# A change to a kernel

A Trainium2 kernel in raw Bass. Each change is traced through the code before it is run; then its result is given, and at the end why.

## The inputs

From the reference program:

~~~python
D_MODEL = 2048
BATCH = 1
SEQ = 256
DEPTH = 1
D_RNN = 2048
RNN_BLOCKS = 16
RNN_BLOCK_W = D_RNN // RNN_BLOCKS
CONV_W = 4
LRU_C = 8.0
HEAD_DIM = 128
HEADS_PER_GROUP = 8
DILATED_GROUPS = ((128, 1), (512, 4), (2048, 16))
N_GROUPS = len(DILATED_GROUPS)
N_ATTN_HEADS = N_GROUPS * HEADS_PER_GROUP
D_QKV = N_ATTN_HEADS * HEAD_DIM
D_ATTN_OUT = HEADS_PER_GROUP * HEAD_DIM
ATTN_BLOCK = 128
ROPE_THETA = 500000.0
ROT_DIM = HEAD_DIM // 4
NORM_EPS = 1e-6
SPLIT_SIZES = (D_RNN, D_RNN, D_QKV, D_QKV, D_QKV, D_ATTN_OUT, D_MODEL, D_MODEL)
D_IN_TOTAL = 2 * D_RNN + 3 * D_QKV + D_ATTN_OUT + 2 * D_MODEL
DEPTH_2 = 2
CHUNK = 64
Q_BLOCK = 128
EPS = 1e-6
N_BRANCH = 3
BRANCH_WIDTH = D_MODEL // 2
A_NOPE = 128
A_ROPE = 64
A_V = 128
A_HEADS = BRANCH_WIDTH // A_V
A_Q_RANK = D_MODEL // 4
A_KV_RANK = D_MODEL // 8
A_ROPE_THETA = 10000.0
B_DK = 64
B_DV = 128
B_HEADS = BRANCH_WIDTH // B_DV
B_ROT = B_DK // 4
B_ROPE_THETA = 500000.0
C_DH = 128
C_LEFT_CHUNKS = 8
def setup_inputs(seed=0):
    out = dict(first_inputs(seed))
    for name, value in second_inputs(seed + 1).items():
        if name != "x":
            out[name + "_2"] = value
    return out
def setup_inputs(seed=0):
    import zlib
    import numpy as np
    out = dict(_drawn_inputs(seed))
    spreads = {}
    factors = {'b_rg': 8.0,
     'b_ig': 8.0,
     'ln_post_g': 3.62,
     'g_pre_2': 6.128,
     'a_g_cq_2': 8.0,
     'a_g_ckv_2': 8.0,
     'a_g_q_2': 8.0,
     'a_g_k_2': 8.0,
     'b_g_q_2': 8.0,
     'b_g_k_2': 8.0,
     'b_lam_2': 3.01,
     'b_g_sub_2': 8.0,
     'c_g_q_2': 8.0,
     'c_g_k_2': 8.0,
     'c_rel_bias_2': 6.784}
    for name, (base, spread) in spreads.items():
        noise = np.random.default_rng([zlib.crc32(name.encode()), seed]).standard_normal(out[name].shape)
        drawn = base * np.exp(spread * noise) if base else spread * noise
        out[name] = jnp.asarray(drawn.astype(out[name].dtype))
    for name, factor in factors.items():
        out[name] = (out[name] * factor).astype(out[name].dtype)
    return out
~~~

## The kernel

This version passes the check below. Parts that the changes do not touch are left out, as marked.

~~~python
from contextlib import ExitStack
import numpy as np
import concourse.bass as bass
from concourse import mybir
F32 = mybir.dt.float32
F32R = mybir.dt.float32r
ALU = mybir.AluOpType
ACT = mybir.ActivationFunctionType
AX = mybir.AxisListType
P = 128
S = 256
D = 2048
NT = D // P
UC = 2048
CH = 256
NCH = D // CH
# ... lines 17 to 20 left out
RNN_X, RNN_G, QKV, D_QKV = 0, 2048, 4096, 3072
Q1, K1, V1 = QKV, QKV + D_QKV, QKV + 2 * D_QKV
Z1 = QKV + 3 * D_QKV
G_RNN, G_ATT = Z1 + 1024, Z1 + 1024 + D
D_IN1 = G_ATT + D
A_CQ, A_CKV, A_KR, A_Z = 0, 512, 768, 832
B_Q = A_Z + 1024
B_K, B_V, B_Z = B_Q + 1024, B_Q + 2048, B_Q + 3072
C_Q = B_Q + 4096
C_K, C_V, C_Z = C_Q + 1024, C_Q + 2048, C_Q + 3072
GATE = C_Q + 4096
D_IN2 = GATE + 3 * D
V_PRE, V_CW, V_CB, V_BR, V_BI, V_LAM, V_POST, N_V1 = 0, 16, 80, 96, 112, 128, 144, 160
W_PRE, W_CQ, W_CKV, W_AQN, W_AQR, W_AKN, W_AKR = 0, 16, 20, 22, 23, 24, 25
W_BQ, W_BK, W_BS, W_QC, W_KC, W_LI, W_1LI, N_V2 = 26, 27, 28, 29, 30, 31, 32, 33
ROT_HALF = {"1": 16, "B": 8}
T_C, T_S, T_R, T_M, N_TAB = 0, 256, 512, 640, 640 + 1152
T_RG = T_M + 384
def events(text):
    out = []
    for word in text.split():
        what = word.rstrip("0123456789-")
        first, _, last = word[len(what):].partition("-")
        out += [(what, j) for j in range(int(first or 0), int(last or first or 0) + 1)]
    return out
# ... lines 46 to 64 stand in the diff
SIDE = {
    "RX": {4: AGAIN, 10: FIRST | FIFTH, 11: FIRST | FIFTH, 12: FIRST},
# ... lines 67 to 74 stand in the diff
SCALE = {"1": 128 ** -0.5, "A": 192 ** -0.5, "B": 64 ** -0.5, "C": 128 ** -0.5}
UNITS = {"1": 24, "A": 6, "B": 12, "C": 12}
def units(kind):
    return UNITS[kind]
def chunk_of_unit(kind):
    if kind == "A":
        return {0: [0], 2: [1, 2], 3: [3], 5: [4]}
    return {j: [j // 2] for j in range(1, units(kind), 2)}
CHUNKS = {"1": 12, "A": 5, "B": 6, "C": 6}
U_RX, U_RG, U_GR, U_YR, U_P1 = 0, 16, 32, 48, 64
C_RX, C_RG, C_GR, C_YR, C_P1 = 0, 8, 16, 24, 32
U_YA = U_P1 + PAIRS * units("1")
C_YA = C_P1 + PAIRS * CHUNKS["1"]
U_WO, C_WO = U_YA + 8, C_YA + 8
U_L, C_L = U_WO + 16, C_WO + 8
LU = {"A": 16}
LC = {"A": 8}
LU_BR, LC_BR = {}, {}
for _k, _n in (("A", "B"), ("B", "C"), ("C", None)):
    LU_BR[_k] = LU[_k] + PAIRS * units(_k)
    LC_BR[_k] = LC[_k] + PAIRS * CHUNKS[_k]
    if _n:
        LU[_n], LC[_n] = LU_BR[_k] + 8, LC_BR[_k] + 8
LU_WO, LC_WO = LU_BR["C"] + 8, LC_BR["C"] + 8
LU_N, LC_N = LU_WO + 16, LC_WO + 8
PI = {"A": 0, "B": 1, "C": 2}
# ... lines 101 to 112 left out
    def done(self, ins):
        ins.then_inc(self.sem, 1)
        self.n += 1
        self.eng.wait_ge(self.sem, self.base + self.n)
# ... lines 117 to 124 left out
def build(nc, xT, w_in, w_gate, w_rnn, w_att, w_o, w_in2, w_uq, w_ukv, w_br, w_out2,
          vec1, vec2, blam, consts, tabs, bias_c, outT):
    ctx = ExitStack()
    with ctx:
# ... lines 129 to 134 left out
        hT = sb("hT", NT * 512, F32R)
        uT = sb("uT", NT * 512, F32R)
        xres = sb("xres", NT * S)
        with nc.sbuf_tensor("mix_r", [P, 10 * S], F32R) as mix_r:
            sq_a = [mix_r[:, 5 * S * h:5 * S * h + 5 * S].rearrange("p (t n) -> p t n", n=S) for h in range(2)]
        mix = sb("mix", NT * S)
        gat = sb("gat", NT * S)
# ... lines 142 to 148 left out
        pg = ctx.enter_context(nc.psum_tensor("pg", [P, 4 * 512], F32))
# ... lines 150 to 157 left out
        g3 = gat[:, :].rearrange("p (t n) -> p t n", n=S)
        cr = corr[:, :].rearrange("p (s t n) -> p s t n", s=2, n=S)
        pg3 = pg[:, :].rearrange("p (b n) -> p b n", n=512)
# ... lines 161 to 170 left out
        sums_of_r = {"B": u3[:, 15, P:2 * P], "C": u3[:, 15, 0:P]}
# ... lines 172 to 192 left out
        hi_done, lo_done, half_done = sem("hi_done"), sem("lo_done"), sem("half_done")
        corr_copied, evac_done = sem("corr_copied"), sem("evac_done")
        bank_done, bank_copied, bank_stored = sem("bank_done"), sem("bank_copied"), sem("bank_stored")
        act_steps, dve_steps = sem("act_steps"), sem("dve_steps")
# ... lines 197 to 223 left out
        def schedule(text):
            slots = {c: [] for c in range(2 * NCH)}
            for c, steps in enumerate(text.split("|")):
# ... lines 227 to 231 left out
        rec_dve = schedule("conv0 || conv1 | e0 ix0 | conv2 | b0 scan0 e1 ix1 | conv3 | ix2 | e2 b1 scan1 | "
                           "ix3 b2 scan2 | e3 | b3 scan3 | out0 out1 | out2 lo0 | out3 lo1 | lo2 lo3")
# ... lines 234 to 250 left out
        def transposed(kind, e):
            if kind == "1":
                return pa3[:, 0:3, 0:SM], pt_1.rearrange("p (m n) -> p m n", m=3)
            if kind == "B" or e == 0:
# ... lines 255 to 269 left out
        def _(sp):
# ... lines 271 to 319 left out
            with sp.Fori(0, PAIRS) as p:
                u = U_P1 + p * units("1")
                for part, base in enumerate((Q1, K1, V1)):
# ... lines 323 to 337 left out
            product(w_o, 0, U_WO)
            for l in range(2):
# ... lines 340 to 352 left out
                for c, col in enumerate(cols):
# ... lines 354 to 374 left out
                for kind, q0 in (("B", B_Q), ("C", C_Q)):
                    if kind == "B":
                        sp.wait_ge(u_ready, 2 * (PAIRS + 12 * l + 4))
                        sp.dma_start(tab[:, :], tabs[2]).then_inc(tab_landed, 16)
                    with sp.Fori(0, PAIRS) as p:
                        u = ul + LU[kind] + p * units(kind)
                        for part in range(4):
                            for j in range(2):
                                wide2(u + 2 * part + j, j, q0 + 1024 * part + p * CH, 1024 * j)
                            if part == 2 and kind == "C":
# ... lines 385 to 396 left out
            for c in range(NCH - 1):
                sp.wait_ge(evac_done, C_L + 2 * LC_N - NCH + c + 3)
                sp.dma_start(x_out[:, 2 * c:2 * c + 2, :], x3[:, 2 * c:2 * c + 2, :]).then_inc(out_stored, 16)
            sp.wait_ge(bank_stored, 1)
            sp.dma_start(x_out[:, NT - 2, :], x3[:, NT - 2, :]).then_inc(out_stored, 16)
            sp.wait_ge(evac_done, C_L + 2 * LC_N + 2)
            sp.dma_start(x_out[:, NT - 1, :], x3[:, NT - 1, :]).then_inc(out_stored, 16)
            sp.wait_ge(out_stored, 16 * (NCH + 1))
        @block.tensor
        def _(pe):
# ... lines 407 to 428 left out
            def feature_major(b, subs, wh, wl, op, ks, start, stop, base, side):
                return in_order(
                    ks, subs, side,
                    lambda k, s: mm(pg3[:, b + s, :], wh[k - base][:, s * P:s * P + P], op[:, k, :], start and k == ks[0], False),
                    lambda k, s: mm(pg3[:, b + s, S:], wl[k - base][:, s * P:s * P + P], op[:, k, 0:S], False,
                                    stop and k == ks[-1]))
            def token_major(b, hiw, both, op, ks, start, stop, base, side):
                return in_order(
                    ks, 2, side,
                    lambda k, s: mm(pg3[:, b + s, :], op[:, k, s * P:s * P + P], both[k - base], start and k == ks[0], False),
                    lambda k, s: mm(pg3[:, b + s, S:], op[:, k, S + s * P:S + s * P + P], hiw[k - base], False,
# ... lines 440 to 450 left out
            def opening(u0, c0, tiles_ready, first_parts, weights_parts=None, summed=None):
                for q in range(4):
                    wh, wl = split_view(q % 2, CH)
                    for h in range(2):
                        if weights_parts is None or (q, h) != (0, 0):
                            pe.wait_ge(lo_done, 2 * (u0 + q) + h + 5)
                        if q == 0:
                            pe.wait_ge(evac_done, c0 + h + 1)
                        parts = [range(4 * q, 4 * q + 2), range(4 * q + 2, 4 * q + 4)] if q or h else first_parts
                        for n, ks in enumerate(parts):
# ... lines 461 to 464 left out
                            ins = feature_major(2 * h, 2, wh, wl, u3, ks, q == 0 and n == 0, q == 3 and n == len(parts) - 1,
                                                4 * q - 4 * h, FIRST)
                        ins.then_inc(half_done, 1)
                        if summed is not None and (q, h) == (3, 0):
                            summed()
            def unit(u, j, c, cj, op, first, last, form="f", subs=2, ready=None, halves=(0, 1), first_parts=None, side=()):
                base = 0 if first else 8
                if form == "k":
                    base, first, last = 0, True, True
# ... lines 474 to 476 left out
                for h in halves:
                    pe.wait_ge(lo_done, 2 * u + h + 5)
                    if first and h == 0 and c is not None:
                        pe.wait_ge(evac_done, c + 1)
                    start, stop = first and h == 0, last and h == 1
# ... lines 482 to 484 left out
                    for n, ks in enumerate(parts):
# ... lines 486 to 494 left out
                    ins.then_inc(half_done, 1)
            def product(u0, c0, op, ready, by_bank=False):
                for j in range(2):
                    for k in range(2):
                        unit(u0 + 2 * j + k, k, c0 + j, j, op, k == 0, k == 1,
                             ready=(lambda ks: ready(ks[0] // 4)) if j == 0 else None,
                             side=FIRST | FIFTH if j == 0 else ())
# ... lines 502 to 511 left out
            def last_unit_by_bank(u, op):
                wh, wl = split_view(1, CH)
                pe.wait_ge(lo_done, 2 * u + 6)
                for s in range(2):
                    col = slice(s * P, s * P + P)
                    for k in range(8, 16):
                        mm(pg3[:, 2 + s, :], wh[k - 8][:, col], op[:, k, :], False, False)
                        ins = mm(pg3[:, 2 + s, S:], wl[k - 8][:, col], op[:, k, 0:S], False, k == 15)
                    if s == 0:
                        ins.then_inc(bank_done, 1)
                ins.then_inc(half_done, 2)
# ... lines 523 to 572 left out
            def squares_sum(kind, l):
                pe.wait_ge(ones_ready, l + 1)
                if kind == "A":
                    for h in range(2):
                        mm(pa3[:, 2, 0:S], sums_of_r["B"], sq_a[h][:, 2, :], h == 0, h == 1)
                for b in range(2):
                    for h in range(2):
                        part = sq_a[h][:, 3 * b:3 * b + 2, :].rearrange("p t n -> p (t n)") if kind == "A" else \
                            u3[:, 8 + 2 * h + b, :]
                        ins = mm(pa3[:, b, :], sums_of_r["B" if kind == "B" else "C"], part, h == 0, h == 1)
# ... lines 583 to 600 left out
            def scores(kind, e):
                blocks = [(m, tq) for m in range(MAPS[kind]) for tq in (0, 1)]
                if kind == "B":
                    blocks = [(0, 1), (1, 1), (0, 0), (1, 0)]
                for m, tq in blocks:
# ... lines 606 to 608 left out
                    else:
                        h = slice(64 * m, 64 * m + 64) if kind == "B" else slice(0, P)
# ... lines 611 to 614 left out
            def transposes(kind, e):
                sc, (out, _) = score_cols(kind, e), transposed(kind, e)
                for m in range(3 if kind == "1" else 1):
                    for b, col in enumerate((S, 0, P)):
# ... lines 619 to 635 left out
            def queries(b, u):
                wh, wl = apart_view(0, 768)
                for out, a in ((pg3[:, b, 0:S], 0), (pg3[:, b, S:], P), (pg3[:, b + 1, 0:S], 2 * P)):
# ... lines 639 to 641 left out
                ins.then_inc(half_done, 2)
            def keys_and_values(b, u):
                wh, wl = apart_view(0, 512)
                for e in range(2):
                    for k in range(2):
                        w = [x[k][:, S * e:S * e + P] for x in (wh, wl)]
                        ins = three_terms(pg3[:, b, e * S:e * S + S], *w, u3[:, 12 + k, 0:S], u3[:, 12 + k, S:], k == 0, k == 1)
                ins.then_inc(a_part, 1)
                vh, vl = ([x.rearrange("p (e n) -> p e n", e=2)[:, :, P:S] for x in w] for w in (wh, wl))
                for t in range(2):
                    for k in range(2):
                        xh, xl = (u3[:, 12 + k, a + t * P:a + t * P + P] for a in (0, S))
                        ins = three_terms(pg3[:, b + 1, t * S:t * S + S], xh, xl, vh[k], vl[k], k == 0, k == 1)
                ins.then_inc(half_done, 2)
            def pair(kind, l, p, u, c, bank=0):
# ... lines 657 to 661 left out
                for what, j in EVENTS[kind]:
                    if kind == "A" and what in "uh":
                        n, halves = (j, (0, 1)) if what == "u" else (j // 2, (j % 2,))
                        near, far = bank, 2 - bank
                        if n == 0:
                            pe.wait_ge(a_ready, l + 1)
                            pe.wait_ge(lo_done, 2 * u + 6)
                            pe.wait_ge(evac_done, c + 1)
                            queries(near, u)
                        elif n == 2:
                            pe.wait_ge(lo_done, 2 * (u + 2) + 6)
                            pe.wait_ge(evac_done, c + 3)
                            keys_and_values(near, u)
                        else:
                            cc, at = (3, far) if n < 4 else (4, near)
                            if n in (1, 4) and 0 in halves:
                                pe.wait_ge(evac_done, c + (2 if n == 1 else 5))
# ... lines 679 to 686 left out
                    elif what == "norm":
                        pe.wait_ge(sq_ready, pi - 4 + 1)
                        squares_sum(kind, l)
                    elif what == "rot":
                        pe.wait_ge(rope_gain, l + 1)
                        pe.wait_ge(evac_done, c + 3)
# ... lines 693 to 701 left out
                    elif what == "t":
                        pe.wait_ge(probs_ready, 2 * pi + j + 1)
                        if j and kind == "B":
# ... lines 705 to 715 left out
            half_product(U_YA, C_YA, 2 * PAIRS, (FIRST, FIRST))
            product(U_WO, C_WO, h3, lambda q: pe.wait_ge(mix_ready, 1 + q), by_bank=True)
            post_sum()
            for l in range(2):
# ... lines 720 to 739 left out
                for kind in "ABC":
# ... lines 741 to 744 left out
                            pair(kind, l, p, ul + LU[kind] + p * units(kind), cl_ + LC[kind] + p * CHUNKS[kind], 2 * n)
                    half_product(ul + LU_BR[kind], cl_ + LC_BR[kind], 2 * (PAIRS + 12 * l + 4 * PI[kind] + PAIRS),
                                 {"A": (FIRST, ()), "B": ((), ()), "C": (FIRST, FIRST)}[kind])
                product(ul + LU_WO, cl_ + LC_WO, h3, lambda q: pe.wait_ge(mix_ready, 4 * l + 5 + q),
                        by_bank=l == 1)
        @block.scalar
        def _(act):
            steps = Steps(act, act_steps)
            rope_keys_passed = [0]
            def hi_rope_keys(u, j, l):
                for h in range(2):
                    act.wait_ge(half_done, 2 * u + h - 3)
                    act.wait_ge(kr_landed[j][h], 32 * (l + 1))
                    nc.scalar.activation(part(j, 0, h, 0, 512), kr_raw[:, j, h, :], ACT.Copy).then_inc(hi_done, 1)
            def hi(u0, j, halves=(0, 1), n=UC // 2):
                landed = 8 * u0 + 16 * (j // 2 + 1 - rope_keys_passed[0])
                for h in halves:
                    if not (isinstance(u0, int) and u0 + j < 2):
                        act.wait_ge(half_done, 2 * (u0 + j) + h - 3)
                    act.wait_ge(raw_landed[j % 2][h], landed)
                    a = h * UC // 2
                    nc.scalar.activation(part(j, 0, h, 0, n), raw[:, bass.ds(j % 2 * UC + a, n)], ACT.Copy)\
                        .then_inc(hi_done, 1)
            def copy_corr(u_last, c, cj, n=2, skipped=0, halves=2):
                act.wait_ge(half_done, 2 * u_last + halves)
                act.wait_ge(evac_done, c + 1)
# ... lines 771 to 778 stand in the diff
                nc.scalar.activation(cr[:, 1, 1, :], pg3[:, 3, S:], ACT.Copy).then_inc(corr_copied, 1)
            def product(u0, c0, gates=None):
                with act.Fori(0, NCH // 2) as i:
                    if gates is not None:
                        gate_sigmoid(i, c0, gates)
                    for j in range(2):
                        hi(u0 + 4 * i, 2 * j + 2)
                        copy_corr(u0 + 4 * i + 2 * j + 1, c0 + 2 * i + j, j)
                        hi(u0 + 4 * i, 2 * j + 3)
            def half_product(u0, c0, g0, last):
                gate_sigmoid(0, c0, g3)
                for i in range(NCH // 2):
                    for j in range(2):
                        copy_corr(u0 + 2 * i + j, c0 + 2 * i + j, j)
                        hi(u0 + 2 * i, j + 2)
                        if j == 0 and i < NCH // 2 - 1:
                            gate_sigmoid(i + 1, c0, g3)
                    if last:
                        act.wait_ge(merged, g0 + 2 * i + 2)
                        nc.scalar.activation(h3[:, bass.ds(4 * i, 4), 0:S], m3[:, bass.ds(4 * i, 4), :], ACT.Copy)\
                            .then_inc(mix_hi, 1)
            def exp_table():
                act.preload_act_table_set("natural_log_exp_and_others")
            def rsqrt(out, mean, scale, sem_=None):
                steps.done(nc.scalar.activation(out, mean, ACT.Ln, bias=eps, scale=scale))
# ... lines 804 to 821 left out
            def gate_sigmoid(i, c0, gates):
                act.wait_ge(evac_done, c0 + 2)
                gt = gates[:, bass.ds(4 * i, 4), :]
                nc.scalar.activation(gt, gt, ACT.Sigmoid).then_inc(g_sig, 1)
            def recurrence(step, q):
                r, i, _, mq = rec(q)
                if step == "tap":
                    xc = rec(q)[2]
                    act.wait_ge(evac_done, C_RG + 2)
# ... lines 831 to 865 left out
                elif step == "gs":
                    act.wait_ge(evac_done, C_RG + 2 * q + 2 + 2)
                    act.wait_ge(rc_scan, q // 2 + 2)
                    nc.scalar.activation(rec_gate[q], g3[:, quarters[q], :], ACT.Sigmoid).then_inc(rc_gs, 1)
# ... lines 870 to 887 left out
            for n, tiles in enumerate(RX_TILES):
                act.wait_ge(x_landed[n - 1] if n else x_first, 16)
                gained(u3, x3, v1[:, V_PRE:V_PRE + NT], tiles).then_inc(hp_hi, 1)
# ... lines 891 to 899 left out
                if n:
                    squares(g3, n - 1)
            opening_end(U_RX, C_RX, 0)
            for c in range(2, NCH):
# ... lines 904 to 906 left out
                if c in (2, 3, 4):
                    split_h(0, g3, {2: (0,), 3: (1, 2), 4: (3,)}[c])
# ... lines 909 to 920 left out
            def exponentials(kind, e, hd):
                nmax, lsum, _ = head_stats(kind, e)
                act.wait_ge(max_ready, hd + 1)
                for n, part in enumerate(softmax_parts(kind, e)):
# ... lines 925 to 930 left out
            def z_sigmoid(z, zt, evacuated, times=1):
                act.preload_act_table(ACT.Sigmoid)
                act.wait_ge(evac_done, evacuated)
                nc.scalar.activation(zt, z, ACT.Sigmoid).then_inc(z_sig, times)
                exp_table()
            def pair(kind, l, p, u, c, bank=0):
                pi = pi_of(kind, l, p)
                ends = chunk_of_unit(kind)
                for what, j in ACT_EVENTS[kind]:
# ... lines 940 to 945 left out
                    elif what == "q":
                        act.wait_ge(evac_done, c + 3 + j)
# ... lines 948 to 951 left out
                    elif what in "uh":
# ... lines 953 to 956 left out
                        if kind in "BC" and j == 3 and what == "u":
                            hi(u, 5, (0,))
                            act.wait_ge(evac_done, c + 2 + 2)
# ... lines 960 to 968 left out
                    elif what == "norm":
# ... lines 970 to 972 left out
                        rsqrt(nt3[:, 5:9, :], pa[:, 0:1024].rearrange("p (t n) -> p t n", n=S),
                              1.0 / (64 if kind == "B" else P), r_ready)
                    elif what == "s":
                        exponentials(kind, j, hd)
                    elif what == "t":
                        act.wait_ge(tr_done, hd + 1)
                        if j and kind in "1B":
                            act.wait_ge(pv_done, 2 * pi + 1)
                        src, dst = transposed(kind, j)
                        nc.scalar.activation(dst, src, ACT.Copy).then_inc(pt_ready, 1)
                    elif what == "p" and kind == "B":
                        act.wait_ge(pv_done, hd + 1)
                        nc.scalar.activation(nt3[:, 2 + 2 * j, :], weighted(kind, j), ACT.Square).then_inc(osq_ready, 1)
                    elif what == "p":
                        split_o(kind, p, j, hd)
                    elif what == "n":
                        act.wait_ge(on_done, n_of(l, p) + j + 1)
                        rsqrt(nt3[:, 3 + 2 * j, :], pa3[:, j, 0:S], 1.0 / P, or_ready)
                    elif what == "o":
                        split_o(kind, p, j, hd)
            with act.Fori(0, PAIRS) as p:
                pair("1", 0, p, U_P1 + p * units("1"), C_P1 + p * CHUNKS["1"])
            act.preload_act_table(ACT.Sigmoid)
            half_product(U_YA, C_YA, G_YA, True)
            exp_table()
            post = v1[:, V_POST:V_POST + NT]
            for c in range(NCH):
                hi(U_WO + 2 * c, 2)
                if c < NCH - 1:
                    copy_corr(U_WO + 2 * c + 1, C_WO + c, c)
# ... lines 1003 to 1009 stand in the diff
            gained(m3, g3, post, tiles_of(NCH - 1)).then_inc(y_scaled, 1)
            act.wait_ge(vec_landed, 32)
            pre = v2[:, W_PRE:W_PRE + NT]
            for n, tiles in enumerate(FIRST_TILES):
                act.wait_ge(x_ready, n + 1)
                gained(u3, x3, pre, tiles).then_inc(hp_hi, 1)
                if n == 2:
                    hi(U_L, 1, (1,))
                if n > 1:
                    squares(m3, n - 2)
            for l in range(2):
                ul, cl_ = U_L + l * LU_N, C_L + l * LC_N
                for c in range(8):
                    for j in range(2):
                        if c == 2:
                            hi_rope_keys(ul + 6 + j, j, l)
                        else:
                            hi(ul, 2 * c + j + 2)
                        if j == 0:
                            if c == 1 - l:
                                norm_scale(2 + l)
                            copy_corr(ul + 2 * c + 1, cl_ + c, c, 1 if c == 3 else 2)
                    if c == 2:
                        rope_keys_passed[0] += 1
                    if c in (1, 2):
                        split_h(1 + l, g3, (2 * c - 2, 2 * c - 1))
                    if c == 3:
                        act.wait_ge(lam_prod, l + 1)
                        nc.scalar.activation(lam2, lam2, ACT.Exp).then_inc(lam_exp, 1)
                        act.wait_ge(evac_done, cl_ + 4 + 2)
                        nc.scalar.activation(m3[:, 6:12, :], m3[:, 0:6, :], ACT.Square)
                        nc.scalar.activation(m3[:, 12, :], kr, ACT.Square).then_inc(a_sq, 1)
                    if c == 5:
                        act.wait_ge(a_sum, l + 1)
                        rsqrt(nt3[:, 0, :], pa3[:, 0, 0:S], 1.0 / 512)
                        rsqrt(nt3[:, 1, :], pa3[:, 0, S:], 1.0 / 256)
                        rsqrt(nt3[:, 2, :], pa3[:, 1, 0:S], 1.0 / 64, a_rs)
                        act.wait_ge(a_val, l + 1)
                        nc.scalar.activation(u3[:, 8:14, 0:S], m3[:, 6:12, :], ACT.Copy).then_inc(a_hi, 1)
                        nc.scalar.activation(u3[:, 15, 0:S], cst[:, P:3 * P], ACT.Copy).then_inc(ones_ready, 1)
                z_sigmoid(z3[:, 0:8, :], g3[:, 8:16, :], cl_ + LC["A"] + 2, PAIRS)
                for kind in "ABC":
                    turns = 2 if kind == "A" else 1
                    with act.Fori(0, PAIRS // turns) as i:
                        mark = steps.loop(i, ACT_PAIR_STEPS[kind] * turns)
                        for n in range(turns):
                            p = i * turns + n
                            pair(kind, l, p, ul + LU[kind] + p * units(kind), cl_ + LC[kind] + p * CHUNKS[kind], 2 * n)
                    steps.end(mark, PAIRS // turns)
                    act.preload_act_table(ACT.Sigmoid)
                    half_product(ul + LU_BR[kind], cl_ + LC_BR[kind], G_L + l * G_N + NCH * PI[kind], kind == "C")
                    exp_table()
                uo, co = ul + LU_WO, cl_ + LC_WO
                if l == 0:
                    act.wait_ge(vec_landed, 48)
# ... lines 1065 to 1075 stand in the diff
                        gained(u3, x3, v2[:, W_PRE:W_PRE + NT], tiles_of(c)).then_inc(hp_hi, 1)
        @block.vector
        def _(dve):
            steps = Steps(dve, dve_steps)
            tt, stt = nc.vector.tensor_tensor, nc.vector.scalar_tensor_tensor
            def lo_rope_keys(u, j):
                for h in range(2):
                    dve.wait_ge(hi_done, 2 * u + h + 1)
                    tt(part(j, 1, h, 0, 512), kr_raw[:, j, h, :], part(j, 0, h, 0, 512).bitcast(F32),
                       ALU.subtract).then_inc(lo_done, 1)
            def lo(u0, j, halves=(0, 1), n=UC // 2):
                for h in halves:
                    dve.wait_ge(hi_done, 2 * (u0 + j) + h + 1)
                    a = h * UC // 2
                    tt(part(j, 1, h, 0, n), raw[:, bass.ds(j % 2 * UC + a, n)], part(j, 0, h, 0, n).bitcast(F32),
                       ALU.subtract).then_inc(lo_done, 1)
            def join(c, cj, out, n=2):
# ... lines 1093 to 1101 stand in the diff
            def store(c, cj, out, n=2):
                join(c, cj, out, n).then_inc(evac_done, 1)
            def product(u0, c0, dest):
                with dve.Fori(0, NCH // 2) as i:
                    for j in range(2):
                        lo(u0 + 4 * i, 2 * j + 2)
                        store(c0 + 2 * i + j, j, dest[:, bass.ds(4 * i + 2 * j, 2), :])
                        lo(u0 + 4 * i, 2 * j + 3)
            def gated(i, j, c0, gates, gate, first):
                c, tiles, t = c0 + 2 * i + j, bass.ds(4 * i + 2 * j, 2), sums_of(j)
                store(c, j, t)
                dve.wait_ge(evac_done, c + 3)
                if j == 0:
                    dve.wait_ge(g_sig, 4 * gates + i + 1)
                gt, mt = gate[:, tiles, :], m3[:, tiles, :]
                if first:
                    tt(mt, t, gt, ALU.mult).then_inc(merged, 1)
                else:
                    steps.done(tt(t, t, gt, ALU.mult))
                    tt(mt, mt, t, ALU.add).then_inc(merged, 1)
            def gated_half_product(u0, c0, gates, first):
                with dve.Fori(0, NCH // 2) as i:
                    mark = steps.loop(i, 0 if first else 2)
                    for j in range(2):
                        gated(i, j, c0, gates, g3, first)
                        lo(u0 + 2 * i, j + 2)
                steps.end(mark, NCH // 2)
            def mixed_half_product(u0, c0, gates, splits):
# ... lines 1130 to 1133 left out
                for i in range(NCH // 2):
                    for j in range(2):
                        gated(i, j, c0, gates, g3, False)
# ... lines 1137 to 1140 left out
            def chunk_squares(c, x):
                dve.wait_ge(evac_done, c + 3)
# ... lines 1143 to 1145 left out
            def add_squares(n):
                dve.wait_ge(n_sum, n)
                tt(sq_sum, sq_sum, sq_new, ALU.add).then_inc(n_sum, 1)
# ... lines 1149 to 1162 left out
            def sum_quarter(k, sq, q):
                dve.wait_ge(n_sq, 4 * k + q + 1)
                steps.done(tt(sq[:, quarters[0], :], sq[:, quarters[0], :], sq[:, quarters[q], :], ALU.add))
            def sum_rest(sq):
                steps.done(tt(sq_new, sq[:, 0:2, :], sq[:, 2:4, :], ALU.add))
                tt(sq_new[:, 0, :], sq_new[:, 0, :], sq_new[:, 1, :], ALU.add).then_inc(n_sum, 1)
# ... lines 1169 to 1175 left out
            def sum_squares(k, sq, u):
# ... lines 1177 to 1179 left out
                steps.done(tt(sq_new, sq[:, 0:2, :], sq[:, 2:4, :], ALU.add))
                tt(sq_new[:, 0, :], sq_new[:, 0, :], sq_new[:, 1, :], ALU.add).then_inc(n_sum, 1)
                lo(u, 3, (1,))
                lo(u, 4)
            def scaled_store(c, cj, out, n=2):
                steps.done(join(c, cj, out, n))
                tt(out, out, over(scale, n), ALU.mult).then_inc(evac_done, 1)
            def over(table, n):
                return table.unsqueeze(1).broadcast_to([table.shape[0], n, S])
            def decay():
# ... lines 1190 to 1194 left out
                steps.done(nc.vector.tensor_scalar(s, y, 2.0, None, ALU.add))
# ... lines 1196 to 1198 left out
                steps.done(nc.vector.tensor_scalar(q, s2, 1.0 / 17, 1.0 / 15, ALU.mult, ALU.add))
                for k in (13, 11, 9, 7, 5, 3, 1):
                    steps.done(tt(q, q, s2, ALU.mult))
                    steps.done(nc.vector.tensor_scalar(q, q, 1.0 / k, None, ALU.add))
                steps.done(tt(q, q, s, ALU.mult))
                steps.done(nc.vector.tensor_scalar(sp_t[0], sp_t[0], 0.0, None, ALU.max))
                steps.done(stt(q, q, 2.0, sp_t[0], ALU.mult, ALU.add))
                nc.vector.tensor_scalar(cl, q, -LRU_C, None, ALU.mult)
                nc.vector.tensor_scalar(ncl, q, LRU_C, None, ALU.mult).then_inc(sp_done, 1)
            def convolution(q):
                _, _, xc, mq = rec(q)
                dve.wait_ge(rc_tap, q + 1)
                for back in (1, 2, 3):
                    for k in range(4):
                        w = V_CW + 16 * (3 - back) + 4 * q + k
                        ins = stt(xc[:, k, back:S], mq[:, k, 0:S - back], v1[:, w:w + 1], xc[:, k, back:S],
                                  ALU.mult, ALU.add)
# ... lines 1216 to 1218 left out
            def recurrence(step, q):
# ... lines 1220 to 1222 left out
                elif step == "e":
                    dve.wait_ge(rc_a2, q + 1)
                    stt(mq, rec_a2, 1.0, mq, ALU.add, ALU.mult).then_inc(rc_e, 1)
# ... lines 1226 to 1232 left out
                elif step == "scan":
                    for k in range(4):
                        ins = nc.vector.tensor_tensor_scan(mq[:, k, :], r[:, k, :], i[:, k, :], 0.0, ALU.mult, ALU.add)
                    ins.then_inc(rc_scan, 1)
                elif step == "out":
                    gq = g3[:, quarters[q], :]
# ... lines 1239 to 1247 left out
            nc.vector.memset(lam2, 0.0).then_inc(evac_done, 2)
            nc.vector.memset(lam, 0.0)
            dve.wait_ge(vec_landed, 16)
            pre1 = v1[:, V_PRE:V_PRE + NT]
            for n, tiles in enumerate(RX_TILES):
# ... lines 1253 to 1261 left out
                else:
                    lo(U_RX, n - 1)
                    sum_quarter(0, g3, n - 1)
            sum_rest(g3)
            opening_end(U_RX, C_RX, 1, m3)
            for q in range(2):
                normed_tiles(g3, pre1, q)
            for c in range(2, NCH):
# ... lines 1270 to 1276 left out
                if c == 2:
                    for q in range(2, 4):
                        normed_tiles(g3, pre1, q)
                if c in (2, 3, 4):
                    for q in {2: (0,), 3: (1, 2), 4: (3,)}[c]:
                        h_lo(0, g3, q)
                if c == 6:
                    decay()
            for c in range(2 * NCH):
# ... lines 1286 to 1290 left out
                dest, t = (g3 if c < NCH else x3), 2 * (c % NCH)
# ... lines 1292 to 1300 left out
            def rotate(x, partner, tmp, n, semaphore):
# ... lines 1302 to 1304 left out
                tt(x, x, tmp, ALU.add).then_inc(semaphore, 1)
# ... lines 1306 to 1311 left out
            def maxima(kind, e, hd):
# ... lines 1313 to 1315 left out
                if e and kind in "1B":
                    dve.wait_ge(tr_done, hd)
                m0 = T_M + (SM * e if kind == "C" else 0)
                steps.done(stt(sc.rearrange("p (m n) -> p m n", m=nm), pa3[:, bank:bank + nm, 0:SM], SCALE[kind],
                               tab[:, m0:m0 + SM * nm].rearrange("p (m n) -> p m n", m=nm), ALU.mult, ALU.add))
                nmax, _, _ = head_stats(kind, e)
                for n, part in enumerate(softmax_parts(kind, e)):
# ... lines 1323 to 1325 left out
            def probabilities(kind, e, hd):
# ... lines 1327 to 1331 left out
                if kind == "B":
# ... lines 1333 to 1338 left out
                else:
                    for n, part in enumerate(parts):
                        ins = nc.vector.tensor_scalar(part, part, rsum[:, n:n + 1], None, ALU.mult)
                ins.then_inc(probs_ready, 1)
            def target(kind, p, cc):
                if kind == "1":
# ... lines 1345 to 1350 left out
                    return g3[:, bass.ds(4 * p + 2 * (cc - 10), 2), :]
                if kind == "A":
                    return g3[:, bass.ds(4 * p + 2 * (cc - 3), 2), :]
# ... lines 1354 to 1356 left out
                return g3[:, bass.ds(4 * p + 2 * (cc - 4), 2), :]
# ... lines 1358 to 1364 left out
            def pair(kind, l, p, u, c, bank=0):
                pi = pi_of(kind, l, p)
                ends = chunk_of_unit(kind)
                for what, j in DVE_EVENTS[kind]:
                    hd = 2 * pi + j
                    if kind == "A" and what in "uh":
                        n, halves = (j, (0, 1)) if what == "u" else (j // 2, (j % 2,))
                        both = [pg3[:, b, :].rearrange("p (t n) -> p t n", n=S) for b in (bank, bank + 1)]
                        if n == 0:
                            dve.wait_ge(half_done, 2 * u + 2)
                            nc.vector.tensor_copy(qk_l[:, 0:2, :], both[0])
                            nc.vector.tensor_copy(qk_l[:, 2:3, :], both[1][:, 0:1, :]).then_inc(evac_done, 1)
                        elif n == 2:
                            dve.wait_ge(a_part, 4 * l + p + 1)
                            nc.vector.tensor_copy(qk_l[:, 3:5, :], both[0]).then_inc(evac_done, 1)
                            dve.wait_ge(half_done, 2 * (u + 2) + 2)
                            nc.vector.tensor_copy(v_l, both[1]).then_inc(evac_done, 1)
                            squares_lo(4 * l + p, 1).then_inc(sq_ready, 1)
                            gate_z(z3[:, bass.ds(2 * p, 2), :], g3[:, bass.ds(2 * p + 8, 2), :], PAIRS + 12 * l + PAIRS)
# ... lines 1384 to 1403 left out
                    elif what == "norm":
                        gq, gk = {"A": (W_AQN, W_AKN), "B": (W_BQ, W_BK), "C": (W_QC, W_KC)}[kind]
# ... lines 1406 to 1412 left out
                        if kind == "B":
# ... lines 1414 to 1416 left out
                    elif what == "rot":
                        if kind == "1":
                            dve.wait_ge(tab_landed, 16)
                            dve.wait_ge(evac_done, c + 2 + j + 1)
                            rotate_near(kind, qk_1[0:32, 2 * j:2 * j + 2, :], nt3[0:32, 0:2, :], 2)
                        elif kind == "A":
# ... lines 1423 to 1426 left out
                            steps.done(tt(q, q, turned, ALU.add))
# ... lines 1428 to 1430 left out
                    elif what == "s":
                        if kind == "C":
# ... lines 1433 to 1436 left out
                    elif (what == "p" and kind != "B") or what == "n":
                        z = z3[:, bass.ds(2 * p + j, 1), :] if kind == "A" else z3[:, j:j + 1, :]
                        o = (o_1 if kind == "1" else o_l)[j]
                        if kind == "B":
# ... lines 1441 to 1446 left out
                        ins.then_inc(o_ready, 1)
                    elif what == "lo":
                        dve.wait_ge(o_hi, hd + 1)
                        ut, o = u3[:, bass.ds(2 * p + j, 1), :], (o_1 if kind == "1" else o_l)[j].unsqueeze(1)
                        tt(ut[:, :, S:], o, ut[:, :, 0:S].bitcast(F32), ALU.subtract).then_inc(u_ready, 1)
            PAIR_STEPS = {"1": 17, "A": 7, "B": 14, "C": 5}
            def pairs(kind, l, u0, c0):
                turns = 2 if kind == "A" else 1
                with dve.Fori(0, PAIRS // turns) as i:
                    mark = steps.loop(i, PAIR_STEPS[kind] * turns)
                    for n in range(turns):
                        p = i * turns + n
                        pair(kind, l, p, u0 + p * units(kind), c0 + p * CHUNKS[kind], 2 * n)
                steps.end(mark, PAIRS // turns)
            pairs("1", 0, U_P1, C_P1)
            mixed_half_product(U_YA, C_YA, 1, 0)
            pre = v2[:, W_PRE:W_PRE + NT]
            clear_sums()
            for c in range(NCH):
                lo(U_WO + 2 * c, 2)
                y = g3[:, 2 * c:2 * c + 2, :]
                if c < NCH - 1:
                    store(C_WO + c, c, y)
                    steps.done(chunk_squares(C_WO + c, y))
                    add_squares(PRE_SUMS[0] + 1 + c)
# ... lines 1472 to 1478 stand in the diff
            tt(sq_new[:, 1, :], g3[:, NT - 1, :], g3[:, NT - 1, :], ALU.mult).then_inc(n_last, 1)
            lo(U_L, 1, (0,))
            dve.wait_ge(x_landed[0], 32)
            dve.wait_ge(vec_landed, 32)
            dve.wait_ge(y_scaled, NCH - 1)
            dve.wait_ge(n_rs, 2)
            def times_factor(n):
                k = slice(FIRST_TILES[n][0], FIRST_TILES[n][-1] + 1)
                steps.done(tt(m3[:, k, :], m3[:, k, :], over(scale, len(FIRST_TILES[n])), ALU.mult))
            def new_x(n):
                k = slice(FIRST_TILES[n][0], FIRST_TILES[n][-1] + 1)
                tt(x3[:, k, :], x3[:, k, :], m3[:, k, :], ALU.add).then_inc(x_ready, 1)
            def first_split(n):
                gained_lo(pre, FIRST_TILES[n], RAW_BASE[1] + 1 + n)
            times_factor(0)
            new_x(0)
            times_factor(1)
            first_split(0)
            new_x(1)
            times_factor(2)
            new_x(2)
            first_split(1)
            first_split(2)
            for n in range(3, len(FIRST_TILES)):
                if n == len(FIRST_TILES) - 1:
# ... lines 1504 to 1510 left out
            def lambda_sums(l):
# ... lines 1512 to 1515 left out
                nc.vector.tensor_reduce(lam2, prod, AX.X, ALU.add).then_inc(lam_prod, 1)
            def lambda_value(l):
                dve.wait_ge(lam_exp, l + 1)
                steps.done(tt(lam, lam2[:, 0:1], lam2[:, 1:2], ALU.subtract))
                steps.done(tt(lam, lam, v2[:, W_LI:W_LI + 1], ALU.add))
            for l in range(2):
                ul, cl_ = U_L + l * LU_N, C_L + l * LC_N
                for c in range(8):
# ... lines 1524 to 1543 left out
                    if c in (0, 1):
                        for q in (2 * c, 2 * c + 1):
                            normed_tiles(g3, pre, q)
                    if 1 <= c <= 4:
                        h_lo(1 + l, g3, c - 1)
                    if c == 2:
                        lambda_sums(l)
                    elif c == 4:
# ... lines 1552 to 1556 left out
                        tt(m3[:, 10, :], m3[:, 10, :], m3[:, 11, :], ALU.add)
                        steps.done(tt(m3[:, 6:8, :], m3[:, 6:8, :], m3[:, 8:10, :], ALU.add))
                        tt(m3[:, 6, :], m3[:, 6, :], m3[:, 7, :], ALU.add).then_inc(a_summed, 1)
                    if c == 5:
                        dve.wait_ge(a_rs, l + 1)
                        for t in range(6):
                            g = W_CQ + t
                            stt(m3[:, 6 + t, :], m3[:, t, :], v2[:, g:g + 1], nt3[:, t // 4, :], ALU.mult, ALU.mult)
                        stt(kr, kr, v2[:, W_AKR:W_AKR + 1], nt3[:, 2, :], ALU.mult, ALU.mult).then_inc(a_val, 1)
                        dve.wait_ge(a_hi, l + 1)
                        tt(u3[:, 8:14, S:], m3[:, 6:12, :], u3[:, 8:14, 0:S].bitcast(F32), ALU.subtract)\
                            .then_inc(a_ready, 1)
                dve.wait_ge(a_rot, l + 1)
                rotate(kr.unsqueeze(1), pa3[:, 2:3, 0:S], nt3[:, 3:4, :], 1, kr_ready)
                for kind in "ABC":
                    pairs(kind, l, ul + LU[kind], cl_ + LC[kind])
                    gates, half = 2 + 3 * l + PI[kind], (ul + LU_BR[kind], cl_ + LC_BR[kind])
                    if kind == "C":
                        mixed_half_product(*half, gates, 4 + 4 * l)
                    else:
                        gated_half_product(*half, gates, kind == "A")
                uo, co = ul + LU_WO, cl_ + LC_WO
                if l == 0:
                    clear_sums()
                    dve.wait_ge(vec_landed, 48)
                for c in range(NCH):
                    last = c == NCH - 1
                    if l == 0 or not last:
                        lo(uo + 2 * c, 2)
                    if l == 0 and c:
# ... lines 1587 to 1596 stand in the diff
                    if l == 0 and last:
                        lo(uo + 2 * c, 3)
                        gained_lo(pre, PAIR_TILES[c], RAW_BASE[2] + 1 + c)
                    if l == 0:
                        steps.done(chunk_squares(co + c, xt))
                        add_squares(PRE_SUMS[1] + 1 + c)
                    if not last:
                        lo(uo + 2 * c, 3)
                if l == 0:
                    dve.wait_ge(n_sum, PRE_SUMS[2] - 1)
                    tt(sq_new[:, 0, :], sq_sum[:, 0, :], sq_sum[:, 1, :], ALU.add).then_inc(n_sum, 1)
ACT_PAIR_STEPS = {"A": 4, "B": 4, "C": 2}
def tables():
    pos = np.arange(S, dtype=np.float32)
    q = np.arange(S)[:, None]
    k = np.arange(S)[None, :]
    out = np.zeros((3, P, N_TAB), np.float32)
    def rope(n, first, half, inv):
        ang = pos[:, None] * inv[None, :].astype(np.float32)
        cos, sin = np.cos(ang).T, np.sin(ang).T
        out[n, :, T_C:T_C + S] = np.where(out[n, :, T_C:T_C + S] == 0, 1, out[n, :, T_C:T_C + S])
        for a, sign, other in ((first, -1.0, first + half), (first + half, 1.0, first)):
            out[n, a:a + half, T_C:T_C + S] = cos
            out[n, a:a + half, T_S:T_S + S] = sign * sin
            for i in range(half):
# ... lines 1622 to 1632 left out
    for n, ms in enumerate((groups, [chunked], [chunked, chunked])):
# ... lines 1634 to 1684 left out
~~~

## The check

Each version is built for the chip and then run in the instruction-level simulator with its race detector on. The run must end, and the outputs must be finite and agree with the reference within bounds. A version can fail by a data race, a semaphore race, a deadlock, NaN or inf, wrong values, a read of memory that it has not written, or a refusal by the build. The simulator fills memory that was never written with NaN and refuses most reads of bytes that still belong to an earlier tile.

## Change 1, to the kernel above

~~~diff
--- before.py
+++ after.py
@@ -46,19 +46,19 @@
 EVENTS = {
     "1": events("u12-15 s0 u16-17 t0 u18 s1 u19-20 p0 t1 u21 p1 u22-23"),
     "A": events("u0-2 h6 rot norm h7-8 s h9-10 t0-1 h11 p0-1"),
-    "B": events("u0-4 norm u5-6 s0 u7-8 t0 s1 u9 p0 h20 t1 h21 p1 h22 n0-1 h23"),
-    "C": events("u0-4 norm u5-6 s0-1 u7-8 t0-1 u9 p0 u10 p1 u11"),
+    "B": events("u0-4 norm u5-6 s0 u7-8 t0 s1 u9 p0 t1 h20-21 p1 h22 n0-1 h23"),
+    "C": events("u0-4 norm u5-6 s0-1 u7-8 t0-1 u9-10 p0-1 u11"),
 }
 ACT_EVENTS = EVENTS | {
     "1": events("u0-11") + EVENTS["1"],
     "A": events("u0 q0 u1 q1 u2 h6 norm h7-8 s0-1 h9-10 t0-1 h11 p0-1"),
-    "B": events("u0-4 norm u5-6 s0 u7-8 t0 s1 u9 p0 h20 t1 h21 p1 h22 n0-1 h23 o0-1"),
+    "B": events("u0-4 norm u5-6 s0 u7-8 t0 s1 u9 p0 t1 h20-21 p1 h22 n0-1 h23 o0-1"),
 }
 DVE_EVENTS = {
     "1": events("u0-2 rot0 u3-4 rot1 u5-6 rot2 u7-8 rot3 u9-10 rot4 u11-12 rot5 u13-15 s0 x0 u16-18 s1 x1 u19-20 p0 u21 lo0 p1 u22 lo1 u23"),
     "A": events("u0 q0 u1-2 h6 rot norm h7-8 s0-1 x0-1 h9-11 p0-1 lo0-1"),
     "B": events("u0-4 norm rot u5-6 s0 x0 u7-8 s1 x1 u9 h20-22 n0-1 h23 lo0-1"),
-    "C": events("u0-4 norm u5-6 s0-1 x0-1 u7-9 p0 u10 lo0 p1 lo1 u11"),
+    "C": events("u0-4 norm u5-6 s0-1 x0-1 u7-10 p0-1 lo0-1 u11"),
 }
 RUNS = -1
 FIRST, FIFTH, AGAIN = frozenset((0,)), frozenset((4,)), frozenset((RUNS, 4))
@@ -67,8 +67,8 @@
     "RG": {4: FIRST, 8: FIRST, 12: FIRST, 16: FIRST, 22: AGAIN, 24: AGAIN},
     "1": {16: FIRST, 18: FIRST, 19: FIRST, 21: FIRST, 22: FIRST},
     "A": {1: FIRST, 3: FIRST | FIFTH, 4: FIFTH, 5: FIFTH},
-    "B": {5: FIRST, 7: FIRST, 9: FIRST, 10: FIRST | FIFTH, 11: FIRST | FIFTH},
-    "C": {5: FIRST, 7: FIRST, 9: FIRST, 10: FIRST, 11: FIRST},
+    "B": {5: FIRST, 7: FIRST, 9: FIRST, 10: FIRST, 11: FIRST | FIFTH},
+    "C": {5: FIRST, 7: FIRST, 9: FIRST, 11: FIRST},
     "head": [{0: FIRST, 3: FIRST, 8: AGAIN, 12: FIRST, 14: FIRST}, {1: FIFTH, 2: AGAIN, 8: AGAIN, 12: FIRST, 14: FIRST}],
 }
 MAPS = {"1": 3, "A": 1, "B": 2, "C": 1}
@@ -771,8 +771,8 @@
                 b = 2 * (cj % 2)
                 nc.scalar.activation(cr[:, cj % 2, 0:n, :], pg3[:, b:b + n, S:], ACT.Copy)\
                     .then_inc(corr_copied, 1 + skipped)
-            def copy_corr_by_bank(u_last, c, n):
-                act.wait_ge(bank_done, n + 1)
+            def copy_corr_by_bank(u_last, c):
+                act.wait_ge(bank_done, 1)
                 act.wait_ge(evac_done, c + 1)
                 nc.scalar.activation(cr[:, 1, 0, :], pg3[:, 2, S:], ACT.Copy).then_inc(bank_copied, 1)
                 act.wait_ge(half_done, 2 * u_last + 2)
@@ -1003,7 +1003,7 @@
                     hi(U_WO + 2 * c, 3)
                     act.wait_ge(evac_done, C_WO + c + 3)
                     gained(m3, g3, post, tiles_of(c)).then_inc(y_scaled, 1)
-            copy_corr_by_bank(U_WO + 2 * NCH - 1, C_WO + NCH - 1, 0)
+            copy_corr_by_bank(U_WO + 2 * NCH - 1, C_WO + NCH - 1)
             hi(U_L, 1, (0,))
             norm_scale(1)
             act.wait_ge(evac_done, C_WO + NCH + 2)
@@ -1065,11 +1065,8 @@
                 for c in range(NCH):
                     if l == 0 or c < NCH - 1:
                         hi(uo + 2 * c, 2)
-                    if l == 1 and c == NCH - 1:
-                        copy_corr_by_bank(uo + 2 * c + 1, co + c, 1)
-                    else:
+                    if l == 0 or c < NCH - 1:
                         copy_corr(uo + 2 * c + 1, co + c, c)
-                    if l == 0 or c < NCH - 1:
                         hi(uo + 2 * c, 3)
                     if l == 0:
                         act.wait_ge(evac_done, co + c + 3)
@@ -1093,9 +1090,9 @@
                 dve.wait_ge(corr_copied, c + 1)
                 b = 2 * (cj % 2)
                 return tt(out, pg3[:, b:b + n, 0:S], cr[:, cj % 2, 0:n, :], ALU.add)
-            def join_bank(c, s, out, n=0):
+            def join_bank(c, s, out):
                 if s == 0:
-                    dve.wait_ge(bank_copied, n + 1)
+                    dve.wait_ge(bank_copied, 1)
                 else:
                     dve.wait_ge(corr_copied, c + 1)
                 return tt(out, pg3[:, 2 + s, 0:S], cr[:, 1, s, :], ALU.add)
@@ -1472,7 +1469,7 @@
                     lo(U_WO + 2 * c, 3)
             last = C_WO + NCH - 1
             dve.wait_ge(n_sum, PRE_SUMS[0] + NCH)
-            steps.done(join_bank(last, 0, g3[:, NT - 2, :], 0))
+            steps.done(join_bank(last, 0, g3[:, NT - 2, :]))
             tt(sq_new[:, 0, :], g3[:, NT - 2, :], g3[:, NT - 2, :], ALU.mult).then_inc(n_last, 1)
             join_bank(last, 1, g3[:, NT - 1, :]).then_inc(evac_done, 1)
             dve.wait_ge(evac_done, last + 3)
@@ -1587,10 +1584,10 @@
                         gained_lo(pre, PAIR_TILES[c - 1], RAW_BASE[2] + c)
                     t, xt = cr[:, c % 2, :, :], x3[:, 2 * c:2 * c + 2, :]
                     if l == 1 and last:
-                        steps.done(join_bank(co + c, 0, t[:, 0, :], 1))
-                        tt(xt[:, 0, :], xt[:, 0, :], t[:, 0, :], ALU.add).then_inc(bank_stored, 1)
-                        steps.done(join_bank(co + c, 1, t[:, 1, :]))
-                        tt(xt[:, 1, :], xt[:, 1, :], t[:, 1, :], ALU.add).then_inc(evac_done, 1)
+                        for n, done in enumerate((bank_done, half_done)):
+                            dve.wait_ge(done, 2 * (uo + 2 * c + 1) + 2 if n else 2)
+                            steps.done(tt(xt[:, n, :], pg3[:, 2 + n, 0:S], xt[:, n, :], ALU.add))
+                            tt(xt[:, n, :], pg3[:, 2 + n, S:], xt[:, n, :], ALU.add)                                .then_inc(evac_done if n else bank_stored, 1)
                         continue
                     steps.done(join(co + c, c, t))
                     tt(xt, xt, t, ALU.add).then_inc(evac_done, 1)
~~~

### Trace

1. The hunks in order.
- H1: reorders event strings. B on TensorE and ScalarE: "p0 h20 t1 h21" becomes "p0 t1 h20-21". C on TensorE and ScalarE (ACT_EVENTS inherits C): "u9 p0 u10 p1" becomes "u9-10 p0-1". C on VectorE: "u7-10 p0-1 lo0-1 u11". Touches tr_done, pt_ready, pv_done, o_ready, o_hi, u_ready, lo_done, hi_done, half_done, banks pa and pg.
- H2: SIDE["B"][10] loses FIFTH; SIDE["C"] loses key 10.
- H3: copy_corr_by_bank loses n and waits bank_done >= 1.
- H4: its first call drops the argument.
- H5: the ScalarE copy for l == 1, c == 7 is removed, with its bank_copied and corr_copied increments.
- H6, H7: join_bank loses n and waits bank_copied >= 1.
- H8: VectorE adds both halves of pg banks 2 and 3 directly into x3 tiles 14 and 15; waits bank_done, half_done; raises bank_stored, evac_done.

2. H3, H4, H6, H7. The remaining calls used n = 0, so both waits were 1 before and are 1 now. After H5 and H8 no other call remains. These hunks are equivalent to the old code.

3. H5, waits and increments removed. Gone are the waits bank_done >= 2, evac_done >= co + 8 and half_done, the second bank_copied increment and the last corr_copied increment. Their consumers were the two join_bank calls that H8 deletes. The printed corr_copied waits are `c + 1` in join and join_bank, at most co + 7 for c = 6, which the copies of c = 0..6 still supply. For l == 0 all eight trips keep the order hi, copy_corr, hi. For l == 1, c = 7 ScalarE now does nothing, so it cannot collide with VectorE on banks 2 and 3.

4. H8, counts. last_unit_by_bank runs under by_bank=True for U_WO and under `by_bank=l == 1`, so bank_done ends at 2, and the n = 0 wait is for 2. U_L = 64 + 96 + 8 + 16 = 184 with PAIRS = 4, which agrees with `PAIRS + 12 * l + 4 * PI[kind]`. LU_WO = 16 + 24 + 8 + 48 + 8 + 48 + 8 = 160, LU_N = 176. For l = 1, uo = 184 + 176 + 160 = 520. The n = 1 wait is half_done >= 2 * (520 + 15) + 2 = 1072, the expression of the removed `act.wait_ge(half_done, 2 * u_last + 2)`. It is the final value, reached by `ins.then_inc(half_done, 2)`.

5. H8, PSUM ordering. Does VectorE read a bank that TensorE still writes? bank_done is attached to the matmul s = 0, k = 15 into bank 2. The Trainium skill, "TensorE: Matmul & The Clock Gate", states that matmuls start and end in program order, so all bank 2 writes are complete. TensorE then writes only bank 3 while VectorE reads bank 2. Bank 3 is read after half_done reaches 1072, carried by the last matmul.

6. H8, operands and same-engine order. Each tt has one PSUM input and one SBUF input, all fp32 of shape [128, 256], starting at partition 0; the Trainium skill, "PSUM — Partial Sum Buffer", allows VectorE one PSUM tensor input. The second add reads what the first wrote; `steps.done` waits on dve_steps between them. n = 1 touches tile 15, disjoint from tile 14. steps.done is called twice as before, and evac_done rises once. SP stores tile 14 after bank_stored >= 1 and tile 15 after evac_done >= C_L + 2 * LC_N + 2, both raised by the final add of the tile. The values are x + hi + corr, which differs from x + (hi + corr) only in rounding.

7. H1, kind B. Each list keeps the same set of events, so the totals and PAIR_STEPS hold. Can t1 ahead of h20 form a cycle? TensorE t1 waits probs_ready >= 2 * pi + 2, raised by VectorE x1. x1 follows u7-8 and s1 on VectorE and precedes its u9 and h20, so it needs nothing from h20. ScalarE t1 waits tr_done >= hd + 1 and pv_done >= 2 * pi + 1; TensorE p0 and t1 both precede h20. TensorE h20 waits lo_done >= 2(u + 10) + 5, which by `lo(u0, j + 2)` style prefetch is produced two units earlier, at u8. ScalarE h20 splits a later unit after half_done of earlier units, which TensorE issues before t1. No cycle appears. The pa region that t1 writes was last read by TensorE's predecessors' consumers; p0 still precedes t1, and the extra wait under `if j and kind == "B"` is in lines left out.

8. H1, kind C, cycles. TensorE order: t0, t1, u9, u10, p0, p1, u11. ScalarE t0, t1 copies precede its u9, so pt_ready is not behind anything later. TensorE u10 starts chunk 5 and waits evac_done >= c + 6, meaning the store of chunk 3 at VectorE u7, well before. VectorE p0 follows u10, whose lo needs hi_done from ScalarE u10, which precedes ScalarE p0. ScalarE p0 (split_o) needs o_ready from VectorE p0, p1 from VectorE p1; VectorE lo0 waits o_hi >= hd + 1 after both. TensorE u11 needs lo_done from VectorE u9. Every wait points backwards in the common order.

9. H1, kind C, buffers. TensorE p1 now follows p0 directly. Does p1 write a pa bank while VectorE p0 reads the result of p0? transposed() branches on `kind == "B" or e == 0`, so C uses different regions for e = 0 and e = 1, and the old list already ran t0-1 together. weighted() and the TensorE "p" waits are left out. In the old order no printed wait put VectorE p0 before TensorE p1: u10 needed only the lo of VectorE u8 and the store at u7. The reordering therefore removes no printed semaphore edge. On VectorE, p1 writes o_l[1], while lo0 reads o_l[0] and u3 tile 2p; the indices are disjoint. p0 reads z, written for chunk 4 before, and moves later only.

10. H2. side is passed to in_order, whose body is left out, so what FIRST and FIFTH emit is not established. The edit follows the event lists: in `B` and `C` a mark stands on a unit or half that comes after a non-unit event. C unit 10 now follows u9 directly and loses its key; B half h21 now follows h20 directly and loses FIFTH, while h20 still follows t1 and keeps FIRST. If `.get` is not used, a missing key 10 would matter, but units 6 and 8 have no key either and sit in the same lists.

11. Weighing. Steps 2 to 6 close on printed lines, except for PAIRS = 4 and the `by_bank` branch of `product` in step 4, which are left out. Steps 7 and 8 find no cycle. Steps 9 and 10 leave open a race hidden in omitted lines, which is possible only. The riskiest new access is the VectorE read of pg bank 2 while TensorE writes bank 3, closed by `dve.wait_ge(done, ... 2)` on bank_done. The forecast is a pass.

Verdict before the run: it passes the check (chance of passing: 80 in 100).

### Result

The version passed the check. It also gave the right result on a Trainium2 chip.

## Why change 1 passed

A near version failed with a data race:

~~~text
PsumBankConflict: PSUM bank conflict (core 0): Activation READ(pg) and the earlier DVE READ(pg) both use PSUM bank 2, partitions 0-31, and nothing orders them: the earlier instruction is DVE instruction #2706 and engine Activation is only synchronized with DVE instructions through #2705.
Prior Instruction I-21482 : DVE TensorTensor wait:S[bank_done]>=2 out=[dt.float32@xres_set+3584:[[4096, 128], [1, 256]]] in=[dt.float32@pg_set+1024:[[2048, 128], [1, 256]], dt.float32@xres_set+3584:[[4096, 128], [1, 256]]] op=AluOpType.add  update:S[dve_steps]++1
[cut]
~~~

From that version to this one (the hunks that bear on the fault; one other is left out):

~~~diff
--- before.py
+++ after.py
@@ -772,6 +772,6 @@
                 nc.scalar.activation(cr[:, cj % 2, 0:n, :], pg3[:, b:b + n, S:], ACT.Copy)\
                     .then_inc(corr_copied, 1 + skipped)
-            def copy_corr_by_bank(u_last, c, n):
-                act.wait_ge(bank_done, n + 1)
+            def copy_corr_by_bank(u_last, c):
+                act.wait_ge(bank_done, 1)
                 act.wait_ge(evac_done, c + 1)
                 nc.scalar.activation(cr[:, 1, 0, :], pg3[:, 2, S:], ACT.Copy).then_inc(bank_copied, 1)
@@ -1066,9 +1066,6 @@
                     if l == 0 or c < NCH - 1:
                         hi(uo + 2 * c, 2)
-                    if l == 1 and c == NCH - 1:
-                        copy_corr_by_bank(uo + 2 * c + 1, co + c, 1)
-                    else:
+                    if l == 0 or c < NCH - 1:
                         copy_corr(uo + 2 * c + 1, co + c, c)
-                    if l == 0 or c < NCH - 1:
                         hi(uo + 2 * c, 3)
                     if l == 0:
@@ -1588,12 +1585,8 @@
                     t, xt = cr[:, c % 2, :, :], x3[:, 2 * c:2 * c + 2, :]
                     if l == 1 and last:
-                        dve.wait_ge(bank_done, 2)
-                        steps.done(tt(xt[:, 0, :], pg3[:, 2, 0:S], xt[:, 0, :], ALU.add))
-                        dve.wait_ge(bank_copied, 2)
-                        tt(xt[:, 0, :], xt[:, 0, :], t[:, 0, :], ALU.add).then_inc(bank_stored, 1)
-                        dve.wait_ge(half_done, 2 * (uo + 2 * c + 1) + 2)
-                        steps.done(tt(xt[:, 1, :], pg3[:, 3, 0:S], xt[:, 1, :], ALU.add))
-                        dve.wait_ge(corr_copied, co + c + 1)
-                        tt(xt[:, 1, :], xt[:, 1, :], t[:, 1, :], ALU.add).then_inc(evac_done, 1)
+                        for n, done in enumerate((bank_done, half_done)):
+                            dve.wait_ge(done, 2 * (uo + 2 * c + 1) + 2 if n else 2)
+                            steps.done(tt(xt[:, n, :], pg3[:, 2 + n, 0:S], xt[:, n, :], ALU.add))
+                            tt(xt[:, n, :], pg3[:, 2 + n, S:], xt[:, n, :], ALU.add)                                .then_inc(evac_done if n else bank_stored, 1)
                         continue
                     steps.done(join(co + c, c, t))
~~~

The risk is the last chunk (`l == 1 and last`), where VectorE reads PSUM banks 2 and 3 directly. The Trainium skill, "PSUM — Partial Sum Buffer", states that two engines on one bank and quadrant collide, read against read and disjoint columns included; the message applies the same rule.

In the near version both readers start on one count. I-21482 is `tt(xt[:, 0, :], pg3[:, 2, 0:S], xt[:, 0, :], ALU.add)` after `bank_done >= 2` (pg offset 1024 = 2 × 512, xres offset 3584 = 14 × 256). The ScalarE reader is cut from the message; by the printed lines it is ScalarE's only read of bank 2 in this chunk, the copy of `pg3[:, 2, S:]` in `copy_corr_by_bank(uo + 2 * c + 1, co + c, 1)`, which also waits for `bank_done >= 2`. `dve.wait_ge(bank_copied, 2)` came only after VectorE's read. Bank 3 has the same pattern (not reported).

Here `if l == 0 or c < NCH - 1:` drops that copy, so VectorE alone reads both halves. `dve.wait_ge(done, 2 * (uo + 2 * c + 1) + 2 if n else 2)` puts each read after that bank's last matmul. The remaining `copy_corr_by_bank` call is safe because `join_bank` waits on `bank_copied` or `corr_copied` before its PSUM read. The near version on a chip: not run.

The trace in hindsight. Step 3 decided it (no ScalarE reader left on banks 2 and 3), with steps 4 to 6. The counts 184, 160, 176, 520 and 1072 recount correctly; PAIRS = 4 is inferred, not printed.

Step 9 is false in "z, written for chunk 4": `C_Z` is `C_Q + 3072`, part 3, units 6 and 7, so chunk 3; chunks 4 and 5 go to `g3`. Step 7 misplaces the wait of ScalarE's `h20`: with the two-unit prefetch that the step itself uses, it splits unit `u + 12`, and `2 * (u0 + j) + h - 3` is then the count after half 0 of unit `u + 10`, TensorE's own `h20`, which now comes after `t1`. No cycle follows, because TensorE's `h20` does not wait on ScalarE's `h20`. In step 10 the word "still" is wrong: `h20` followed `p0` in the old list and follows `t1` only in the new one.

Steps 7 and 8 assumed the two-unit prefetch inside `pair`, step 9 the regions of `transposed()` and `weighted()`, step 10 the meaning of `side`; all are left out. The pass settles these doubts for the simulator's checks, and the chip run gave right values.

To carry over. When a change lets VectorE read a PSUM bank directly after the matmul's semaphore, list every other engine that reads that bank on the same count. Remove that reader, order the two reads by a wait, for example its completion wait before the new read, or put them in different banks or quadrants, since disjoint columns of one bank and quadrant still conflict.
